# A change to a kernel

A Trainium2 kernel in Tile. Each change is traced through the code before it is run; then its result is given, and at the end why.

## The inputs

From the reference program:

~~~python
D_MODEL = 2048
BATCH = 1
SEQ = 256
DEPTH = 2
N_MIXERS = 2
HEAD_DIM = 128
ROPE_THETA = 10000.0
NORM_EPS = 1e-6
D_FF = 4 * D_MODEL
Q_BLOCK = 128
NEG = -1e30
BIG = 1e30
NSA_HEADS = D_MODEL // HEAD_DIM
NSA_KV_HEADS = 4
NSA_GROUP = NSA_HEADS // NSA_KV_HEADS
CMP_BLOCK = 32
CMP_STRIDE = 16
CMP_HIDDEN = 2 * HEAD_DIM
SLC_BLOCK = 64
SLC_TOPN = 16
SLC_QCHUNK = 64
WIN = 512
NSA_IN = NSA_HEADS * HEAD_DIM + 6 * NSA_KV_HEADS * HEAD_DIM + 3 * NSA_HEADS
DIFF_HEADS = D_MODEL // (2 * HEAD_DIM)
DIFF_IN = 3 * DIFF_HEADS * 2 * HEAD_DIM
kernel_name = "hybrid_nsa_diffattn_sqrelu_adaln"
_drawn_inputs = setup_inputs
def setup_inputs(seed: int = 0) -> dict:
    key = jax.random.key(seed)
    ks = jax.random.split(key, 24)
    f32 = jnp.float32
    D, L = D_MODEL, DEPTH
    n_nsa = (DEPTH + 1) // 2
    n_diff = DEPTH // 2
    def nrm(k, shape, s):
        return jax.random.normal(k, shape, f32) * s
    x = nrm(ks[0], (BATCH, SEQ, D), 1.0)
    c = nrm(ks[1], (BATCH, D), 1.0)
    positions = (jax.random.randint(ks[2], (BATCH, 1), 0, 1024, dtype=jnp.int32)
                 + jnp.arange(SEQ, dtype=jnp.int32)[None, :])
    return {
        "x": x,
        "c": c,
        "positions": positions,
        "ada_w": nrm(ks[3], (L, D, 6 * D), 0.5 * D ** -0.5),
        "ada_b": nrm(ks[4], (L, 6 * D), 0.01),
        "attn_norm_g": 1.0 + nrm(ks[5], (L, D), 0.02),
        "mlp_norm_g": 1.0 + nrm(ks[6], (L, D), 0.02),
        "mlp_w1": nrm(ks[7], (L, D, D_FF), D ** -0.5),
        "mlp_w2": nrm(ks[8], (L, D_FF, D), D_FF ** -0.5),
        "nsa_w_in": nrm(ks[9], (n_nsa, D, NSA_IN), D ** -0.5),
        "nsa_w_out": nrm(ks[10], (n_nsa, NSA_HEADS * HEAD_DIM, D), (NSA_HEADS * HEAD_DIM) ** -0.5),
        "nsa_q_norm": 1.0 + nrm(ks[11], (n_nsa, HEAD_DIM), 0.02),
        "nsa_k_norm": 1.0 + nrm(ks[12], (n_nsa, 3, HEAD_DIM), 0.02),
        "nsa_cmp_pos": nrm(ks[13], (n_nsa, 2, CMP_BLOCK, HEAD_DIM), 0.1),
        "nsa_cmp_w1": nrm(ks[14], (n_nsa, 2, CMP_BLOCK, HEAD_DIM, CMP_HIDDEN), (CMP_BLOCK * HEAD_DIM) ** -0.5),
        "nsa_cmp_w2": nrm(ks[15], (n_nsa, 2, CMP_HIDDEN, HEAD_DIM), CMP_HIDDEN ** -0.5),
        "diff_w_in": nrm(ks[16], (n_diff, D, DIFF_IN), D ** -0.5),
        "diff_w_out": nrm(ks[17], (n_diff, DIFF_HEADS * 2 * HEAD_DIM, D), (DIFF_HEADS * 2 * HEAD_DIM) ** -0.5),
        "diff_q_norm": 1.0 + nrm(ks[18], (n_diff, HEAD_DIM), 0.02),
        "diff_k_norm": 1.0 + nrm(ks[19], (n_diff, HEAD_DIM), 0.02),
        "diff_lambda": nrm(ks[20], (n_diff, 4, HEAD_DIM), 0.1),
        "diff_sub_norm": 1.0 + nrm(ks[21], (n_diff, 2 * HEAD_DIM), 0.02),
    }
def setup_inputs(seed=0):
    import zlib
    import numpy as np
    out = dict(_drawn_inputs(seed))
    spreads = {}
    factors = {'attn_norm_g': 8.0,
     'mlp_norm_g': 4.423,
     'nsa_q_norm': 8.0,
     'nsa_k_norm': 8.0,
     'nsa_cmp_pos': 6.113,
     'diff_q_norm': 8.0,
     'diff_k_norm': 8.0,
     'diff_sub_norm': 8.0}
    for name, (base, spread) in spreads.items():
        noise = np.random.default_rng([zlib.crc32(name.encode()), seed]).standard_normal(out[name].shape)
        drawn = base * np.exp(spread * noise) if base else spread * noise
        out[name] = __import__('jax').numpy.asarray(drawn.astype(out[name].dtype))
    for name, factor in factors.items():
        out[name] = (out[name] * factor).astype(out[name].dtype)
    return out
~~~

## The kernel

This version passes the check below.

~~~python
import math
from contextlib import ExitStack
import numpy as np
import concourse.bacc as bacc
import concourse.bass as bass
import concourse.tile as tile
from concourse import mybir
from concourse.bass_utils import run_bass_kernel_spmd
F32 = mybir.dt.float32
F32R = mybir.dt.float32r
BF16 = mybir.dt.bfloat16
I32 = mybir.dt.int32
AF = mybir.ActivationFunctionType
ALU = mybir.AluOpType
PSUM = bass.MemoryType.PSUM
P = 128
T = 256
TT = T // P
D = 2048
KT = D // P
DFF = 8192
DEPTH = 2
HP_OFF = 0
DH = 128
HALF = DH // 2
EPS = 1e-6
THETA = 10000.0
NEG = -1e30
HEADS = 16
GROUPS = 4
CMP_BLOCK = 32
CMP_STRIDE = 16
NCMP = (T - CMP_BLOCK) // CMP_STRIDE + 1
LAM_INIT = 0.8 - 0.6 * math.exp(-0.3 * 1)
GATE_PAD = 128
WS_COLS = 3 * 512 + GATE_PAD
NVEC = 6 * KT
SM_C = 0
SM_B = SM_C + KT
SM_AG = SM_B + DEPTH * NVEC
SM_MG = SM_AG + DEPTH * KT
SM_POS = SM_MG + DEPTH * KT
SM_SUB = SM_POS + 2 * CMP_BLOCK
SM_N = SM_SUB + 2
ROW_Q, ROW_KC, ROW_KS, ROW_KW, ROW_DQ, ROW_DK, ROW_LAM = 0, 1, 2, 3, 4, 5, 6
CO_ID, CO_INV, CO_RM, CO_M0 = 0, 128, 192, 193
CO_N = CO_M0 + 288
def build(nc, a):
    with tile.TileContext(nc) as tc, ExitStack() as ctx:
        emit(ctx, tc, nc, a)
def emit(ctx, tc, nc, a):
    pool = lambda name, **kw: ctx.enter_context(tc.tile_pool(name=name, **kw))
    cst = pool("cst", bufs=1)
    xp = pool("xp", bufs=1)
    actp = pool("actp", bufs=8)
    rawp = pool("rawp", bufs=5)
    adap = pool("adap", bufs=3)
    whp = pool("whp", bufs=3)
    wlp = pool("wlp", bufs=3)
    kvp = pool("kvp", bufs=1)
    sm = pool("sm", bufs=2)
    wkp = pool("wkp", bufs=1)
    mmp = pool("mmp", bufs=4, space=PSUM)
    sdp = pool("sdp", bufs=4, space=PSUM)
    V, S, G, TE = nc.vector, nc.scalar, nc.gpsimd, nc.tensor
    def act(out, in_, func=AF.Copy, **kw):
        S.activation(out=out, in_=in_, func=func, **kw)
    def tt(out, in0, in1, op):
        V.tensor_tensor(out=out, in0=in0, in1=in1, op=op)
    def stt(out, in0, scalar, in1, op0, op1, **kw):
        V.scalar_tensor_tensor(out, in0, scalar, in1, op0=op0, op1=op1, **kw)
    def ts(out, in0, s1, s2, op0, op1=None):
        if op1 is None:
            V.tensor_scalar(out, in0, s1, None, op0=op0)
        else:
            V.tensor_scalar(out, in0, s1, s2, op0=op0, op1=op1)
    def sd(name):
        return sdp.tile([P, 512], F32, tag="sd", name=name)
    smallT = cst.tile([P, SM_N], F32, name="smallT")
    nc.scalar.dma_start(smallT, a["smallT"])
    co = cst.tile([P, CO_M0], F32, name="co")
    nc.scalar.dma_start(co, a["consts"][:, :CO_M0])
    posi = cst.tile([P, 3], I32, name="posi")
    nc.scalar.dma_start(posi, a["posT"])
    xT = xp.tile([P, KT, T], F32, name="xT")
    for q in range(4):
        nc.scalar.dma_start(xT[:, q * 4:(q + 1) * 4, :], a["xT"][:, q * 4:(q + 1) * 4, :])
    ident = co[:, CO_ID:CO_ID + P]
    ones = cst.tile([P, P], F32, name="ones")
    V.memset(ones, 1.0)
    nhalf = cst.tile([P, 8], F32, name="nhalf")
    V.memset(nhalf, -0.5)
    maskb = cst.tile([P, 288], BF16, name="maskb")
    with tc.tile_pool(name="mkp", bufs=1) as mkp:
        mk = mkp.tile([P, 288], F32, name="mk")
        nc.scalar.dma_start(mk, a["consts"][:, CO_M0:CO_N])
        V.tensor_copy(maskb, mk)
    identb = cst.tile([P, P], BF16, name="identb")
    V.tensor_copy(identb, ident)
    mask0 = maskb[:, 0:272]
    maskA = maskb[:, 272:288]
    causal = maskb[:, 0:P]
    rowmask = co[:16, CO_RM:CO_RM + 1]
    cbc = cst.tile([P, D], F32, name="cbc")
    cs = cst.tile([P, KT], F32, name="cs")
    cT = smallT[:, SM_C:SM_C + KT]
    act(cs, cT, AF.Exp, scale=-1.0)
    ts(cs, cs, 1.0, None, ALU.add)
    V.reciprocal(cs, cs)
    tt(cs, cs, cT, ALU.mult)
    for q in range(4):
        ps = sd("cps")
        for j in range(4):
            dg = sm.tile([P, P], F32, tag="dg", name="dg", bufs=1)
            ts(dg, ident, cs[:, q * 4 + j:q * 4 + j + 1], None, ALU.mult)
            TE.matmul(ps[:, j * P:(j + 1) * P], ones, dg, start=True, stop=True)
        act(cbc[:, q * 512:(q + 1) * 512], ps)
    adaacc = {}
    mod = cst.tile([P, DEPTH, 6, KT], F32, name="mod")
    bT = smallT[:, SM_B:SM_B + DEPTH * NVEC].rearrange("p (l v) -> p l v", l=DEPTH)
    last_load = [None]
    def acc_tile(l, vec):
        if (l, vec) not in adaacc:
            adaacc[l, vec] = sm.tile([P, KT, 2], F32, tag="adaacc", name="adaacc", bufs=3)
        return adaacc[l, vec]
    def ada_tile(l, vec, kt):
        e = vec * KT + kt
        for j in range(2):
            r = adap.tile([P, 1024], F32, tag="ada", name="adaraw")
            if last_load[0] is not None:
                with tc.issue_after(last_load[0]):
                    nc.sync.dma_start(r, a["adaT"][l, e, :, j * 1024:(j + 1) * 1024])
            else:
                nc.sync.dma_start(r, a["adaT"][l, e, :, j * 1024:(j + 1) * 1024])
            stt(r, r, 1.0, cbc[:, j * 1024:(j + 1) * 1024], ALU.mult, ALU.mult,
                accum_out=acc_tile(l, vec)[:, kt, j:j + 1])
    def ada_one(l, vec, kt):
        e = vec * KT + kt
        ac = acc_tile(l, vec)
        stt(mod[:, l, vec, kt:kt + 1], ac[:, kt, 0:1], bT[:, l, e:e + 1], ac[:, kt, 1:2], ALU.add, ALU.add)
    def ada_vec(l, vec):
        e = vec * KT
        m = mod[:, l, vec, :]
        tt(m, acc_tile(l, vec)[:, :, 0], acc_tile(l, vec)[:, :, 1], ALU.add)
        tt(m, m, bT[:, l, e:e + KT], ALU.add)
    ada_q = []
    for l in range(DEPTH):
        for vec in range(6):
            if (l, vec) in ((0, 0), (0, 1)):
                continue
            for kt in range(KT):
                ada_q.append((l, vec, kt))
    ada_pos = [0]
    ada_credit = [0.0]
    def ada_step(rate):
        ada_credit[0] += rate
        while ada_credit[0] >= 1.0 - 1e-9 and ada_pos[0] < len(ada_q):
            l, vec, kt = ada_q[ada_pos[0]]
            ada_tile(l, vec, kt)
            ada_pos[0] += 1
            ada_credit[0] -= 1.0
            if kt == KT - 1:
                ada_vec(l, vec)
    def ada_until(l, vec):
        while ada_pos[0] < len(ada_q) and ada_q[ada_pos[0]][:2] <= (l, vec):
            ada_credit[0] = 0.0
            ada_step(1.0)
    def split(raw, n=1024):
        with tc.high_priority(offset=HP_OFF):
            return split_(raw, n)
    def split_(raw, n=1024):
        H = whp.tile([P, 1024], F32R, tag="wh", name="wH")
        L = wlp.tile([P, 1024], F32R, tag="wl", name="wL")
        act(H[:, :n], raw[:, :n])
        tt(L[:, :n], raw[:, :n], H[:, :n].bitcast(F32), ALU.subtract)
        return H, L
    def load(src, n=1024):
        raw = rawp.tile([P, 1024], F32, tag="raw", name="raw")
        with tc.high_priority(offset=HP_OFF):
            last_load[0] = nc.sync.dma_start(raw[:, :n], src).ins
        return raw
    def act_tile(name):
        return actp.tile([P, 2, 4, T], F32R, tag="act", name=name)
    def xs_mm(ps, tiles, kt, t, H, L, off, n, first, last):
        at = tiles[kt // 4]
        xh = at[:, 0, kt % 4, t * P:(t + 1) * P]
        xl = at[:, 1, kt % 4, t * P:(t + 1) * P]
        TE.matmul(ps, xh, H[:, off:off + n], start=first, stop=False)
        TE.matmul(ps, xh, L[:, off:off + n], start=False, stop=False)
        TE.matmul(ps, xl, H[:, off:off + n], start=False, stop=last)
    def ws_mm(ps, tiles, kt, H, L, off, first, last):
        at = tiles[kt // 4]
        xh = at[:, 0, kt % 4, :]
        xl = at[:, 1, kt % 4, :]
        TE.matmul(ps, H[:, off:off + P], xh, start=first, stop=False)
        TE.matmul(ps, H[:, off:off + P], xl, start=False, stop=False)
        TE.matmul(ps, L[:, off:off + P], xh, start=False, stop=last)
    def mm_tile(name):
        return mmp.tile([P, 512], F32, tag="mm", name=name)
    def xs_group(name, srcs, tiles, rate):
        ps = [mm_tile(f"{name}{t}") for t in range(TT)]
        for u in range(4):
            for hf in range(2):
                H, L = split(load(srcs(u)[:, hf * 1024:(hf + 1) * 1024]))
                for j in range(2):
                    kt = u * 4 + hf * 2 + j
                    for t in range(TT):
                        xs_mm(ps[t], tiles, kt, t, H, L, j * 512, 512, kt == 0, kt == KT - 1)
            ada_step(rate)
        return ps
    def ws_group(name, srcs, tiles, rate):
        ps = [mm_tile(f"{name}{t}") for t in range(2)]
        for u in range(4):
            for hf in range(2):
                H, L = split(load(srcs(u)[:, hf * 1024:(hf + 1) * 1024]))
                for j in range(2):
                    kt = u * 4 + hf * 2 + j
                    for n in range(4):
                        ws_mm(ps[n // 2][:, (n % 2) * T:(n % 2 + 1) * T], tiles, kt, H, L,
                              j * 512 + n * P, kt == 0 and n % 2 == 0, kt == KT - 1 and n % 2 == 1)
            ada_step(rate)
        return ps
    class Stats:
        def __init__(self):
            self.acc = None
        def add(self, kt):
            if self.acc is None:
                self.t = wkp.tile([P, 3, T], F32, tag="PT", name="nst", bufs=2)
                self.acc = self.t[:, 0, :]
                act(self.acc, xT[:, kt, :], AF.Square)
                return
            sq = sm.tile([P, T], F32, tag="nsq", name="nsq")
            act(sq, xT[:, kt, :], AF.Square)
            tt(self.acc, self.acc, sq, ALU.add)
        def rstd(self):
            ps = sd("nps")
            TE.matmul(ps[:, :T], ones, self.acc, start=True, stop=True)
            v = self.t[:, 1, :]
            ts(v, ps[:, :T], 1.0 / D, EPS, ALU.mult, ALU.add)
            y = sm.tile([P, T], F32, tag="nsq", name="ny")
            act(y, v, AF.Ln)
            act(y, y, AF.Exp, scale=-0.5)
            u = sm.tile([P, T], F32, tag="nsq", name="nu")
            stt(u, y, -0.5, v, ALU.mult, ALU.mult)
            tt(u, u, y, ALU.mult)
            r = self.t[:, 2, :]
            stt(r, u, 1.5, y, ALU.add, ALU.mult)
            return r
    def modulate(tiles, kt, rstd, A, sh):
        t = sm.tile([P, T], F32, tag="nsq", name="nt")
        stt(t, xT[:, kt, :], A, rstd, ALU.mult, ALU.mult)
        H = tiles[kt // 4][:, 0, kt % 4, :]
        act(H, t, AF.Identity, bias=sh)
        stt(tiles[kt // 4][:, 1, kt % 4, :], t, sh, H.bitcast(F32), ALU.add, ALU.subtract)
    Amod = cst.tile([P, DEPTH, 2, KT], F32, name="Amod")
    ag = smallT[:, SM_AG:SM_AG + DEPTH * KT].rearrange("p (l k) -> p l k", l=DEPTH)
    mg = smallT[:, SM_MG:SM_MG + DEPTH * KT].rearrange("p (l k) -> p l k", l=DEPTH)
    def make_A(l, which):
        stt(Amod[:, l, which, :], mod[:, l, 1 if which == 0 else 4, :], 1.0,
            (ag if which == 0 else mg)[:, l, :], ALU.add, ALU.mult)
    st = Stats()
    for kt in range(KT):
        st.add(kt)
    rstd = st.rstd()
    inv = co[:, CO_INV:CO_INV + HALF]
    trc = cst.tile([P, 3, HALF], F32, name="trc")
    trs = cst.tile([P, 3, 2, HALF], F32, name="trs")
    def trig():
        with tc.tile_pool(name="trp", bufs=1) as tp:
            pf = tp.tile([P, 3], F32, name="pf")
            V.tensor_copy(pf, posi)
            ang = tp.tile([P, 3, HALF], F32, name="ang")
            for i in range(3):
                ts(ang[:, i, :], inv, pf[:, i:i + 1], None, ALU.mult)
            magic = 1.5 * 2.0 ** 23
            kf = tp.tile([P, 3, HALF], F32, name="kf")
            ts(kf, ang, 1.0 / (2 * math.pi), magic, ALU.mult, ALU.add)
            ts(kf, kf, magic, None, ALU.subtract)
            kh = tp.tile([P, 3, HALF], F32, name="kh")
            ts(kh, kf, 2.0 ** -11, magic, ALU.mult, ALU.add)
            ts(kh, kh, magic, 2.0 ** 11, ALU.subtract, ALU.mult)
            tt(kf, kf, kh, ALU.subtract)
            p1 = 6.28125
            p2 = float(np.float32(round((2 * math.pi - p1) * 2 ** 22) / 2 ** 22))
            p3 = float(np.float32(2 * math.pi - p1 - p2))
            for p in (p1, p2, p3):
                stt(ang, kh, -p, ang, ALU.mult, ALU.add)
                stt(ang, kf, -p, ang, ALU.mult, ALU.add)
            pi = 3.1415925
            ts(ang, ang, pi, -pi, ALU.min, ALU.max)
            act(trs[:, :, 1, :], ang, AF.Sin)
            ts(trs[:, :, 0, :], trs[:, :, 1, :], -1.0, None, ALU.mult)
            stt(ang, ang, -1.0, ang, ALU.mult, ALU.max)
            ts(ang, ang, -1.0, math.pi / 2, ALU.mult, ALU.add)
            act(trc, ang, AF.Sin)
    trig()
    def rope_table(row, lo, n, name):
        rb = sm.tile([P, 2, HALF], F32, tag="rb", name="rb", bufs=1)
        nc.scalar.dma_start(rb.rearrange("p a b -> p (a b)"),
                            a["rows"][:, row * DH:(row + 1) * DH].to_broadcast([P, DH]))
        tab = cst.tile([P, 2, 2, 2, HALF], F32, tag="tab", name=name, bufs=2)
        c, s = tab[:, 0, 0:n], tab[:, 1, 0:n]
        tt(c, trc[:, lo:lo + n].unsqueeze(2).to_broadcast([P, n, 2, HALF]),
           rb.unsqueeze(1).to_broadcast([P, n, 2, HALF]), ALU.mult)
        for hh in range(2):
            tt(s[:, :, hh, :], trs[:, lo:lo + n, hh, :],
               rb[:, 1 - hh, :].unsqueeze(1).to_broadcast([P, n, HALF]), ALU.mult)
        return (tab[:, 0].rearrange("p t h e -> p t (h e)"), tab[:, 1])
    def sumsq(src, n, name):
        ss = sm.tile([P, 4], F32, tag="ss", name=name, bufs=4)
        for h in range(n):
            jk = sm.tile([P, DH], F32, tag="jk", name="jk", bufs=1)
            act(jk[:src.shape[0], :], src[:, h, :], AF.Square, accum_out=ss[:src.shape[0], h:h + 1])
        return ss
    def rope(dst, src, tab, t, n, np_=P):
        C, Sn = tab
        t2 = sm.tile([P, 4, DH], F32, tag="t2", name="t2", bufs=1)
        tt(dst, src, C[:np_, t].unsqueeze(1).to_broadcast([np_, n, DH]), ALU.mult)
        for hh in range(2):
            tt(t2[:np_, :n, hh * HALF:(hh + 1) * HALF], src[:, :, (1 - hh) * HALF:(2 - hh) * HALF],
               Sn[:np_, t, hh].unsqueeze(1).to_broadcast([np_, n, HALF]), ALU.mult)
        tt(dst, dst, t2[:np_, :n], ALU.add)
    def k_norm_rope(src, tab, t, n, np_=P):
        ss = sumsq(src, n, "kss")
        r = sm.tile([P, 4], F32, tag="ss", name="krs", bufs=4)
        ts(r[:np_, :n], ss[:np_, :n], 1.0 / DH, EPS, ALU.mult, ALU.add)
        G.tensor_tensor(out=r[:np_, :n], in0=r[:np_, :n], in1=nhalf[:np_, :n], op=ALU.pow)
        kn = sm.tile([P, 4, DH], F32, tag="qr", name="kn")
        for h in range(n):
            act(kn[:np_, h, :], src[:, h, :], AF.Copy, scale=r[:np_, h:h + 1])
        kr = sm.tile([P, 4, DH], F32, tag="qr", name="kr")
        rope(kr[:np_, :n], kn[:np_, :n], tab, t, n, np_)
        return kr
    def q_norm_rope(src, tab, t):
        ss = sumsq(src, 4, "qss")
        qs = sm.tile([P, 2, 4], F32, tag="qs", name="qs", bufs=4)
        ts(qs[:, 0], ss, EPS * DH, None, ALU.add)
        G.tensor_tensor(out=qs[:, 0], in0=qs[:, 0], in1=nhalf[:, :4], op=ALU.pow)
        ts(qs[:, 1], qs[:, 0], -1.0, None, ALU.mult)
        qr = sm.tile([P, 4, DH], F32, tag="qr", name="qr")
        rope(qr, src, tab, t, 4)
        return qr, qs
    def transpose4(src):
        ps = sd("tps")
        for h in range(4):
            TE.transpose(ps[:, h * P:(h + 1) * P], src[:, h, :], ident)
        return ps.rearrange("p (h t) -> p h t", h=4)
    def w_out_phase(name, src, tiles, l, rate):
        stn = Stats()
        for nb in range(4):
            ps = ws_group(f"{name}{nb}_", lambda u: src[nb, u], tiles, rate)
            if nb == 0:
                ada_until(l, 2)
            for n in range(4):
                kt = nb * 4 + n
                stt(xT[:, kt, :], ps[n // 2][:, (n % 2) * T:(n % 2 + 1) * T], mod[:, l, 2, kt:kt + 1],
                    xT[:, kt, :], ALU.mult, ALU.add)
                stn.add(kt)
        return stn
    def mlp(l, stn, rates, final):
        ada_until(l, 4)
        make_A(l, 1)
        r = stn.rstd()
        h2 = [act_tile(f"h2_{l}_{i}") for i in range(4)]
        for kt in range(KT):
            modulate(h2, kt, r, Amod[:, l, 1, kt:kt + 1], mod[:, l, 3, kt:kt + 1])
        stx = Stats()
        for c in range(4):
            hid = [act_tile(f"hd_{l}_{c}_{i}") for i in range(4)]
            for nb in range(4):
                ps = ws_group(f"m1_{l}_{c}_{nb}_", lambda u: a["w1"][l, c * 4 + nb, u], h2, rates[c == 0])
                for b in range(2):
                    rl = sm.tile([P, 512], F32, tag="qr", name="rl")
                    act(rl, ps[b], AF.Relu)
                    sq = sm.tile([P, 512], F32, tag="pp", name="sq", bufs=4)
                    act(sq, rl, AF.Square)
                    kt = nb * 4 + b * 2
                    H = hid[nb][:, 0, b * 2:b * 2 + 2, :]
                    act(H, sq.rearrange("p (a t) -> p a t", a=2))
                    tt(hid[nb][:, 1, b * 2:b * 2 + 2, :], sq.rearrange("p (a t) -> p a t", a=2),
                       H.bitcast(F32), ALU.subtract)
            if c == 0:
                ada_until(l, 5)
            for nb in range(4):
                ps = ws_group(f"m2_{l}_{c}_{nb}_", lambda u: a["w2"][l, c, nb, u], hid, rates[0])
                for n in range(4):
                    kt = nb * 4 + n
                    stt(xT[:, kt, :], ps[n // 2][:, (n % 2) * T:(n % 2 + 1) * T],
                        mod[:, l, 5, kt:kt + 1], xT[:, kt, :], ALU.mult, ALU.add)
                    if c == 3 and not final:
                        stx.add(kt)
                if c == 3 and final:
                    nc.scalar.dma_start(a["out"][:, nb * 4:(nb + 1) * 4, :], xT[:, nb * 4:(nb + 1) * 4, :])
        return stx
    h = [act_tile(f"h_{i}") for i in range(4)]
    kT = kvp.tile([P, GROUPS, 528], F32, tag="kT", name="kT")
    Vt = kvp.tile([P, TT, 2, 512], F32, tag="Vt", name="Vt")
    vcmp = cst.tile([16, GROUPS, DH], F32, name="vcmp")
    gate = cst.tile([P, TT, 48], F32, name="gate")
    kcT = [actp.tile([P, GROUPS, 272], F32, tag="act", name=f"kcT{i}") for i in range(2)]
    for i in range(2):
        V.memset(kcT[i][:, :, 256:272], 0.0)
    ps_c = [[mm_tile(f"psc{i}{b}") for b in range(2)] for i in range(2)]
    ps_v = [sd(f"psv{t}") for t in range(TT)]
    ps_g = sd("psg")
    for kt in range(KT):
        ada_tile(0, 1, kt)
        ada_tile(0, 0, kt)
        ada_one(0, 1, kt)
        ada_one(0, 0, kt)
        stt(Amod[:, 0, 0, kt:kt + 1], mod[:, 0, 1, kt:kt + 1], 1.0, ag[:, 0, kt:kt + 1], ALU.add, ALU.mult)
        H, L = split(load(a["ws"][kt, :, :1024]))
        H2, L2 = split(load(a["ws"][kt, :, 1024:], WS_COLS - 1024), WS_COLS - 1024)
        modulate(h, kt, rstd, Amod[:, 0, 0, kt:kt + 1], mod[:, 0, 0, kt:kt + 1])
        f, la = kt == 0, kt == KT - 1
        for i in range(2):
            for n in range(4):
                ws_mm(ps_c[i][n // 2][:, (n % 2) * T:(n % 2 + 1) * T], h, kt, H, L, i * 512 + n * P, f and n % 2 == 0,
                      la and n % 2 == 1)
        for t in range(TT):
            xs_mm(ps_v[t], h, kt, t, H2, L2, 0, 512, f, la)
        ws_mm(ps_g[:, :T], h, kt, H2, L2, 512, f, la)
    for i in range(2):
        for b in range(2):
            act(kcT[i][:, b * 2:b * 2 + 2, 0:T], ps_c[i][b].rearrange("p (g t) -> p g t", g=2))
    for t in range(TT):
        act(Vt[:, t, 0, :], ps_v[t])
    gT = wkp.tile([P, T], F32, tag="PcT", name="gT", bufs=2)
    act(gT[:48, :], ps_g[:48, :T])
    for t in range(TT):
        ps = sd("gps")
        TE.transpose(ps[:, :48], gT[:48, t * P:(t + 1) * P], ident[:48, :48])
        act(gate[:, t, :], ps[:, :48], AF.Exp, scale=-1.0)
    ts(gate, gate, 1.0, None, ALU.add)
    V.reciprocal(gate, gate)
    tab_c = rope_table(ROW_KC, 2, 1, "tab_c")
    posE = smallT[:, SM_POS:SM_POS + 2 * CMP_BLOCK]
    w2c = wkp.tile([P, 2, 2, DH], F32, tag="qT", name="w2c", bufs=1)
    nc.scalar.dma_start(w2c, a["cw2"])
    for i in range(2):
        hp = sd("hidps")
        kv = kcT[i].rearrange("p g (n l) -> p l g n", l=CMP_STRIDE)
        for lu in range(4):
            raws = [load(a["cw1"][i, lu, :, q * 1024:(q + 1) * 1024]) for q in range(2)]
            bl = actp.tile([P, 8, 4, 16], F32, tag="act", name="bl")
            l0 = lu * 8
            n0 = l0 // CMP_STRIDE
            tt(bl, kv[:, l0 % CMP_STRIDE:l0 % CMP_STRIDE + 8, :, n0:n0 + 16],
               posE[:, i * CMP_BLOCK + l0:i * CMP_BLOCK + l0 + 8].unsqueeze(2).unsqueeze(3)
               .to_broadcast([P, 8, 4, 16]), ALU.add)
            for j in range(8):
                TE.matmul(hp[:64, :256], bl[:, j].rearrange("p g n -> p (g n)"),
                          raws[j // 4][:, j % 4 * 256:(j % 4 + 1) * 256], start=(l0 + j == 0), stop=(l0 + j == 31))
            ada_step(0.7)
        e = wkp.tile([64, 256], F32, tag="PcT", name="he", bufs=2)
        act(e, hp[:64, :256], AF.Exp, scale=-1.0)
        ts(e, e, 1.0, None, ALU.add)
        V.reciprocal(e, e)
        tt(e, hp[:64, :256], e, ALU.mult)
        tp = sd("htp")
        for f in range(2):
            TE.transpose(tp[:, f * 64:(f + 1) * 64], e[:, f * P:(f + 1) * P], ident[:64, :64])
        if i == 0:
            hT = wkp.tile([P, 2, 64], F32, tag="PcT", name="hT", bufs=2)
            V.tensor_copy(hT, tp[:, :128].rearrange("p (f n) -> p f n", f=2))
            kp = sd("kcp")
            for f in range(2):
                TE.matmul(kp[:64, :DH], hT[:, f, :], w2c[:, 0, f, :], start=(f == 0), stop=(f == 1))
            kr = k_norm_rope(kp[:64, :DH].unsqueeze(1), tab_c, 0, 1, 64)
            kq = sd("kcq")
            TE.transpose(kq[:, :64], kr[:64, 0, :], ident[:64, :64])
            V.tensor_copy(kT[:, :, 256:272], kq[:, :64].rearrange("p (g n) -> p g n", g=4))
        else:
            hT = wkp.tile([P, 2, 64], F32, tag="PcT", name="hTv", bufs=2)
            V.tensor_copy(hT, tp[:, :128].rearrange("p (f n) -> p f n", f=2))
            vp = sd("vcp")
            for g in range(4):
                for f in range(2):
                    TE.matmul(vp[:16, g * DH:(g + 1) * DH], hT[:, f, g * 16:(g + 1) * 16], w2c[:, 1, f, :],
                              start=(f == 0), stop=(f == 1))
            ts(vcmp.rearrange("p g d -> p (g d)"), vp[:16, :], rowmask, None, ALU.mult)
    tab_ks = rope_table(ROW_KS, 0, 2, "tab_ks")
    tab_kw = rope_table(ROW_KW, 0, 2, "tab_kw")
    NR = 0.8
    blocks = a["wi"]
    for bi, tab, offs in ((0, tab_ks, (128, 0)), (1, tab_kw, (272, 400))):
        ps = xs_group(f"k{bi}_", lambda u: blocks[bi, u], h, NR)
        for t in range(TT):
            kr = k_norm_rope(ps[t].rearrange("p (g d) -> p g d", g=4), tab, t, 4)
            tp = transpose4(kr)
            act(kT[:, :, offs[t]:offs[t] + P], tp)
    ps = xs_group("vw_", lambda u: blocks[2, u], h, NR)
    for t in range(TT):
        act(Vt[:, t, 1, :], ps[t])
    tab_q = rope_table(ROW_Q, 0, 2, "tab_q")
    o = []
    for g in range(GROUPS):
        ps = xs_group(f"q{g}_", lambda u: blocks[3 + g, u], h, NR)
        qT = wkp.tile([P, 4, TT, P], F32, tag="qT", name="qT", bufs=1)
        qss = []
        for t in range(TT):
            qr, qs = q_norm_rope(ps[t].rearrange("p (g d) -> p g d", g=4), tab_q, t)
            qss.append(qs)
            tp = transpose4(qr)
            act(qT[:, :, t, :], tp)
        og = act_tile(f"o_{g}")
        o.append(og)
        for r in range(4):
            hd = g * 4 + r
            kg = kT[:, g]
            Pt = []
            for t in range(TT):
                s1 = sd("sc1")
                Pm = sm.tile([P, 528], F32, tag="pp", name="Pm", bufs=4)
                mx = sm.tile([P, 3], F32, tag="mx", name="mx", bufs=4)
                su = sm.tile([P, 3], F32, tag="mx", name="su", bufs=4)
                if t == 0:
                    TE.matmul(s1[:, :272], qT[:, r, t, :], kg[:, 128:400], start=True, stop=False)
                    TE.matmul(s1[:, :272], identb, mask0, start=False, stop=True)
                    segs = ((2, s1[:, 144:272], Pm[:, 0:128]), (1, s1[:, 0:128], Pm[:, 128:256]),
                            (0, s1[:, 128:144], Pm[:, 512:528]))
                else:
                    s2 = sd("sc2")
                    TE.matmul(s1[:, :272], qT[:, r, t, :], kg[:, 0:272], start=True, stop=False)
                    TE.matmul(s1[:, 0:128], identb, causal, start=False, stop=False)
                    TE.matmul(s1[:, 256:272], identb, maskA, start=False, stop=True)
                    TE.matmul(s2[:, :256], qT[:, r, t, :], kg[:, 272:528], start=True, stop=False)
                    TE.matmul(s2[:, 128:256], identb, causal, start=False, stop=True)
                    segs = ((2, s2[:, 0:256], Pm[:, 256:512]), (1, s1[:, 0:256], Pm[:, 0:256]),
                            (0, s1[:, 256:272], Pm[:, 512:528]))
                for b, src, _ in segs:
                    V.tensor_reduce(out=mx[:, b:b + 1], in_=src, axis=mybir.AxisListType.X, op=ALU.max)
                ts(mx, mx, qss[t][:, 1, r:r + 1], None, ALU.mult)
                for b, src, dst in segs:
                    act(dst, src, AF.Exp, scale=qss[t][:, 0, r:r + 1], bias=mx[:, b:b + 1],
                        accum_out=su[:, b:b + 1])
                V.reciprocal(su, su)
                tt(su, su, gate[:, t, hd:hd + 33:16], ALU.mult)
                for b, _, dst in segs:
                    ts(dst, dst, su[:, b:b + 1], None, ALU.mult)
                Pt.append(Pm)
            PT = wkp.tile([P, 2, 384], F32, tag="PT", name="PT", bufs=2)
            PcT = wkp.tile([16, TT, P], F32, tag="PcT", name="PcT", bufs=2)
            for br in range(2):
                pp = sd("ptps")
                if br == 0:
                    srcs = (Pt[0][:, 128:256], Pt[1][:, 128:256], Pt[1][:, 0:128])
                else:
                    srcs = (Pt[0][:, 0:128], Pt[1][:, 256:384], Pt[1][:, 384:512])
                for j, s_ in enumerate(srcs):
                    TE.transpose(pp[:, j * P:(j + 1) * P], s_, ident)
                TE.transpose(pp[:16, 384:512], Pt[br][:, 512:528], ident)
                if br == 0:
                    act(PT[:, br, :], pp[:, :384])
                else:
                    V.tensor_copy(PT[:, br, :], pp[:, :384])
                V.tensor_copy(PcT[:, br, :], pp[:16, 384:512])
            ops = sd("ops")
            for br in range(2):
                TE.matmul(ops[:, 0:T], Vt[:, 0, br, g * DH:(g + 1) * DH], PT[:, br, 0:T],
                          start=(br == 0), stop=False)
                TE.matmul(ops[:, P:T], Vt[:, 1, br, g * DH:(g + 1) * DH], PT[:, br, T:384],
                          start=False, stop=False)
            TE.matmul(ops[:, 0:T], vcmp[:, g, :], PcT.rearrange("p a b -> p (a b)"), start=False, stop=True)
            act(og[:, 0, r, :], ops[:, 0:T])
            tt(og[:, 1, r, :], ops[:, 0:T], og[:, 0, r, :].bitcast(F32), ALU.subtract)
    stn = w_out_phase("nwo", a["nwo"], o, 0, NR)
    stx = mlp(0, stn, (0.3, 1.0), False)
    ada_until(1, 1)
    make_A(1, 0)
    r = stx.rstd()
    h1 = [act_tile(f"h1_{i}") for i in range(4)]
    for kt in range(KT):
        modulate(h1, kt, r, Amod[:, 1, 0, kt:kt + 1], mod[:, 1, 0, kt:kt + 1])
    tab_dq = rope_table(ROW_DQ, 0, 2, "tab_dq")
    tab_dk = rope_table(ROW_DK, 0, 2, "tab_dk")
    lamb = sm.tile([P, 4, DH], F32, tag="t2", name="lamb", bufs=1)
    nc.scalar.dma_start(lamb.rearrange("p a b -> p (a b)"),
                        a["rows"][:, ROW_LAM * DH:(ROW_LAM + 4) * DH].to_broadcast([P, 4 * DH]))
    lamt = cst.tile([P, 4], F32, name="lamt")
    lj = sm.tile([P, DH], F32, tag="jk", name="lj", bufs=1)
    for i in range(2):
        stt(lj, lamb[:, 2 * i, :], 1.0, lamb[:, 2 * i + 1, :], ALU.mult, ALU.mult,
            accum_out=lamt[:, i:i + 1])
    act(lamt[:, 0:2], lamt[:, 0:2], AF.Exp)
    tt(lamt[:, 2:3], lamt[:, 0:1], lamt[:, 1:2], ALU.subtract)
    ts(lamt[:, 3:4], lamt[:, 2:3], LAM_INIT, -1.0, ALU.add, ALU.mult)
    nlam = lamt[:, 3:4]
    subg = cst.tile([P, 2], F32, name="subg")
    ts(subg, smallT[:, SM_SUB:SM_SUB + 2], 1.0 - LAM_INIT, None, ALU.mult)
    DR = 0.75
    od = []
    for g in range(4):
        ps = xs_group(f"dv{g}_", lambda u: a["di"][g * 3, u], h1, DR)
        vd = kvp.tile([P, TT, 512], F32, tag="Vt", name="vd", bufs=1)
        for t in range(TT):
            act(vd[:, t, :], ps[t])
        kd = kvp.tile([P, 4, TT, P], F32, tag="kT", name="kd", bufs=1)
        ps = xs_group(f"dk{g}_", lambda u: a["di"][g * 3 + 1, u], h1, DR)
        for t in range(TT):
            kr = k_norm_rope(ps[t].rearrange("p (g d) -> p g d", g=4), tab_dk, t, 4)
            act(kd[:, :, t, :], transpose4(kr))
        ps = xs_group(f"dq{g}_", lambda u: a["di"][g * 3 + 2, u], h1, DR)
        qT = wkp.tile([P, 4, TT, P], F32, tag="qT", name="dqT", bufs=1)
        qss = []
        for t in range(TT):
            qr, qs = q_norm_rope(ps[t].rearrange("p (g d) -> p g d", g=4), tab_dq, t)
            qss.append(qs)
            act(qT[:, :, t, :], transpose4(qr))
        og = act_tile(f"od_{g}")
        od.append(og)
        for hh in range(2):
            aT = wkp.tile([P, 2, 384], F32, tag="PT", name="aT", bufs=2)
            aps = sd("aps")
            for t in range(TT):
                n = (t + 1) * P
                s = sd("dsc").rearrange("p (c k) -> p c k", c=2)
                for c in range(2):
                    TE.matmul(s[:, c, :n], qT[:, hh * 2 + c, t, :],
                              kd[:, hh * 2 + c].rearrange("p t k -> p (t k)")[:, :n],
                              start=True, stop=False)
                    TE.matmul(s[:, c, t * P:n], identb, causal, start=False, stop=True)
                mx = sm.tile([P, 3], F32, tag="mx", name="dmx", bufs=4)
                su = sm.tile([P, 3], F32, tag="mx", name="dsu", bufs=4)
                V.tensor_reduce(out=mx[:, 0:2], in_=s[:, :, :n], axis=mybir.AxisListType.X, op=ALU.max)
                tt(mx[:, 0:2], mx[:, 0:2], qss[t][:, 1, hh * 2:hh * 2 + 2], ALU.mult)
                Pm = sm.tile([P, 2, T], F32, tag="pp", name="dPm", bufs=4)
                for c in range(2):
                    act(Pm[:, c, :n], s[:, c, :n], AF.Exp, scale=qss[t][:, 0, hh * 2 + c:hh * 2 + c + 1],
                        bias=mx[:, c:c + 1], accum_out=su[:, c:c + 1])
                V.reciprocal(su[:, 0:2], su[:, 0:2])
                tt(su[:, 1:2], su[:, 1:2], nlam, ALU.mult)
                ts(Pm[:, 1, :n], Pm[:, 1, :n], su[:, 1:2], None, ALU.mult)
                stt(Pm[:, 0, :n], Pm[:, 0, :n], su[:, 0:1], Pm[:, 1, :n], ALU.mult, ALU.add)
                for j in range(t + 1):
                    TE.transpose(aps[:, (t + j) * P:(t + j + 1) * P], Pm[:, 0, j * P:(j + 1) * P], ident)
            V.tensor_copy(aT[:, 0, :], aps[:, :384])
            ops = sd("dops").rearrange("p (t e) -> p t e", t=2)
            TE.matmul(ops[:, 0, :], aT[:, 0, 0:P], vd[:, 0, hh * T:(hh + 1) * T], start=True, stop=True)
            for j in range(2):
                TE.matmul(ops[:, 1, :], aT[:, 0, (1 + j) * P:(2 + j) * P], vd[:, j, hh * T:(hh + 1) * T],
                          start=(j == 0), stop=(j == 1))
            ss = sm.tile([P, 4], F32, tag="ss", name="dss", bufs=4)
            on = sm.tile([P, TT, T], F32, tag="pp", name="on", bufs=4)
            for t in range(TT):
                act(on[:, t, :], ops[:, t, :], AF.Square, accum_out=ss[:, t:t + 1])
            ts(ss[:, 0:2], ss[:, 0:2], 1.0 / T, EPS, ALU.mult, ALU.add)
            G.tensor_tensor(out=ss[:, 2:4], in0=ss[:, 0:2], in1=nhalf[:, 0:2], op=ALU.pow)
            for t in range(TT):
                act(on[:, t, :], ops[:, t, :], AF.Copy, scale=ss[:, 2 + t:3 + t])
            tp = sd("otp").rearrange("p (e t) -> p e t", e=2)
            for e in range(2):
                for t in range(TT):
                    TE.transpose(tp[:, e, t * P:(t + 1) * P], on[:, t, e * P:(e + 1) * P], ident)
            for e in range(2):
                Hd = og[:, 0, hh * 2 + e, :]
                act(Hd, tp[:, e, :], AF.Copy, scale=subg[:, e:e + 1])
                stt(og[:, 1, hh * 2 + e, :], tp[:, e, :], subg[:, e:e + 1], Hd.bitcast(F32),
                    ALU.mult, ALU.subtract)
    stn = w_out_phase("dwo", a["dwo"], od, 1, DR)
    mlp(1, stn, (0.3, 1.0), True)
    ada_until(DEPTH - 1, 5)
def c_(v):
    return np.ascontiguousarray(v)
def kernel(x, c, positions, ada_w, ada_b, attn_norm_g, mlp_norm_g, mlp_w1, mlp_w2,
           nsa_w_in, nsa_w_out, nsa_q_norm, nsa_k_norm, nsa_cmp_pos, nsa_cmp_w1, nsa_cmp_w2,
           diff_w_in, diff_w_out, diff_q_norm, diff_k_norm, diff_lambda, diff_sub_norm):
    f = lambda v: np.asarray(v)
    (x, c, positions, ada_w, ada_b, attn_norm_g, mlp_norm_g, mlp_w1, mlp_w2, nsa_w_in, nsa_w_out,
     nsa_q_norm, nsa_k_norm, nsa_cmp_pos, nsa_cmp_w1, nsa_cmp_w2, diff_w_in, diff_w_out, diff_q_norm,
     diff_k_norm, diff_lambda, diff_sub_norm) = [f(v) for v in (
         x, c, positions, ada_w, ada_b, attn_norm_g, mlp_norm_g, mlp_w1, mlp_w2, nsa_w_in, nsa_w_out,
         nsa_q_norm, nsa_k_norm, nsa_cmp_pos, nsa_cmp_w1, nsa_cmp_w2, diff_w_in, diff_w_out, diff_q_norm,
         diff_k_norm, diff_lambda, diff_sub_norm)]
    def fm(v):
        return v.reshape(-1, P).T
    def units(w):
        k, n = w.shape
        return c_(w.reshape(k // 512, 4, P, n // 512, 512).transpose(3, 0, 2, 1, 4).reshape(
            n // 512, k // 512, P, 2048))
    ins = {}
    ins["xT"] = c_(x[0].T.reshape(KT, P, T).transpose(1, 0, 2))
    ins["smallT"] = c_(np.concatenate(
        [fm(c[0]), fm(ada_b.reshape(-1)), fm(attn_norm_g.reshape(-1)), fm(mlp_norm_g.reshape(-1)),
         nsa_cmp_pos[0].reshape(2 * CMP_BLOCK, DH).T, fm(diff_sub_norm[0])], axis=1))
    ins["rows"] = c_(np.concatenate(
        [nsa_q_norm[0], nsa_k_norm[0].reshape(-1), diff_q_norm[0], diff_k_norm[0],
         diff_lambda[0].reshape(-1)])[None, :])
    cpos = positions[0][np.minimum(CMP_STRIDE * (np.arange(P) % 16) + CMP_BLOCK - 1, T - 1)]
    ins["posT"] = c_(np.stack([positions[0, :P], positions[0, P:], cpos], axis=1))
    ins["adaT"] = c_(ada_w.transpose(0, 2, 1).reshape(DEPTH, NVEC, P, D))
    wi = nsa_w_in[0]
    q_, kc, vc, ks, vs, kw, vw, ga = np.split(wi, [2048, 2560, 3072, 3584, 4096, 4608, 5120], axis=1)
    ins["ws"] = c_(np.concatenate(
        [kc, vc, vs, ga, np.zeros((D, GATE_PAD - 48), np.float32)], axis=1).reshape(KT, P, WS_COLS))
    ins["wi"] = units(np.concatenate([ks, kw, vw, q_], axis=1))
    ins["nwo"] = units(nsa_w_out[0])
    dq, dk, dv = np.split(diff_w_in[0], 3, axis=1)
    ins["di"] = units(np.concatenate(
        [m[:, i * 512:(i + 1) * 512] for i in range(4) for m in (dv, dk, dq)], axis=1))
    ins["dwo"] = units(diff_w_out[0])
    ins["w1"] = c_(np.stack([units(mlp_w1[l]) for l in range(DEPTH)]))
    ins["w2"] = c_(np.stack([np.stack([units(mlp_w2[l, i * 2048:(i + 1) * 2048]) for i in range(4)])
                             for l in range(DEPTH)]))
    ins["cw1"] = c_(nsa_cmp_w1[0].reshape(2, 4, 8, DH, 256).transpose(0, 1, 3, 2, 4).reshape(2, 4, DH, 2048))
    ins["cw2"] = c_(nsa_cmp_w2[0].reshape(2, 2, P, DH).transpose(2, 0, 1, 3))
    qi = np.arange(P)
    caus = np.where(qi[None, :] <= qi[:, None], 0.0, NEG)
    def cmask(t):
        n = np.arange(16)
        tok = qi[:, None] + t * P
        m = np.where((CMP_STRIDE * n + CMP_BLOCK - 1)[None, :] <= tok, 0.0, NEG)
        m[:, NCMP] = np.where(tok[:, 0] < CMP_BLOCK - 1, 0.0, NEG)
        return m
    inv = (THETA ** (-np.arange(HALF) / HALF)).astype(np.float32)
    ins["consts"] = c_(np.concatenate(
        [np.eye(P), np.broadcast_to(inv, (P, HALF)), (np.arange(P) < NCMP)[:, None],
         caus, cmask(0), caus, cmask(1)], axis=1).astype(np.float32))
    nc = bacc.Bacc("TRN2", target_bir_lowering=False, num_devices=1)
    a = {n: nc.dram_tensor(n, list(v.shape), mybir.dt.from_np(v.dtype), kind="ExternalInput").ap()
         for n, v in ins.items()}
    a["out"] = nc.dram_tensor("out_xT", [P, KT, T], F32, kind="ExternalOutput").ap()
    build(nc, a)
    nc.finalize() if not nc.is_finalized() else None
    res = run_bass_kernel_spmd(nc, [ins], core_ids=[0])
    o = res.results[0]["out_xT"]
    return c_(np.asarray(o).transpose(1, 0, 2).reshape(D, T).T)[None]
~~~

## The check

Each version is built for the chip and then run in the instruction-level simulator with its race detector on. The run must end, and the outputs must be finite and agree with the reference within bounds. A version can fail by a data race, a semaphore race, a deadlock, NaN or inf, wrong values, a read of memory that it has not written, or a refusal by the build. The simulator fills memory that was never written with NaN and refuses most reads of bytes that still belong to an earlier tile. Tile gives a tile its slot at its first write; tiles of one tag take their slots in the order in which the code first writes them, while other ready work may be reordered; a deadlock over slots is found when the kernel is built.

## Change 1, to the kernel above

~~~diff
--- before.py
+++ after.py
@@ -21,6 +21,8 @@
 DFF = 8192
 DEPTH = 2
 HP_OFF = 0
+PS_MM, PS_SD, PS_SC = 4, 1, 3
+NEARLY = 2
 DH = 128
 HALF = DH // 2
 EPS = 1e-6
@@ -60,8 +62,9 @@
     kvp = pool("kvp", bufs=1)
     sm = pool("sm", bufs=2)
     wkp = pool("wkp", bufs=1)
-    mmp = pool("mmp", bufs=4, space=PSUM)
-    sdp = pool("sdp", bufs=4, space=PSUM)
+    mmp = pool("mmp", bufs=PS_MM, space=PSUM)
+    sdp = pool("sdp", bufs=PS_SD, space=PSUM)
+    scp = pool("scp", bufs=PS_SC, space=PSUM) if PS_SC else sdp
     V, S, G, TE = nc.vector, nc.scalar, nc.gpsimd, nc.tensor
     def act(out, in_, func=AF.Copy, **kw):
         S.activation(out=out, in_=in_, func=func, **kw)
@@ -76,6 +79,8 @@
             V.tensor_scalar(out, in0, s1, s2, op0=op0, op1=op1)
     def sd(name):
         return sdp.tile([P, 512], F32, tag="sd", name=name)
+    def sc(name):
+        return scp.tile([P, 512], F32, tag="sc" if PS_SC else "sd", name=name)
     smallT = cst.tile([P, SM_N], F32, name="smallT")
     nc.scalar.dma_start(smallT, a["smallT"])
     co = cst.tile([P, CO_M0], F32, name="co")
@@ -208,9 +213,8 @@
                         xs_mm(ps[t], tiles, kt, t, H, L, j * 512, 512, kt == 0, kt == KT - 1)
             ada_step(rate)
         return ps
-    def ws_group(name, srcs, tiles, rate):
-        ps = [mm_tile(f"{name}{t}") for t in range(2)]
-        for u in range(4):
+    def ws_part(ps, srcs, tiles, rate, us):
+        for u in us:
             for hf in range(2):
                 H, L = split(load(srcs(u)[:, hf * 1024:(hf + 1) * 1024]))
                 for j in range(2):
@@ -219,6 +223,9 @@
                         ws_mm(ps[n // 2][:, (n % 2) * T:(n % 2 + 1) * T], tiles, kt, H, L,
                               j * 512 + n * P, kt == 0 and n % 2 == 0, kt == KT - 1 and n % 2 == 1)
             ada_step(rate)
+    def ws_group(name, srcs, tiles, rate):
+        ps = [mm_tile(f"{name}{t}") for t in range(2)]
+        ws_part(ps, srcs, tiles, rate, range(4))
         return ps
     class Stats:
         def __init__(self):
@@ -347,10 +354,16 @@
         return ps.rearrange("p (h t) -> p h t", h=4)
     def w_out_phase(name, src, tiles, l, rate):
         stn = Stats()
+        early = [[mm_tile(f"{name}{nb}_{t}") for t in range(2)] for nb in range(NEARLY)]
+        for nb in range(NEARLY):
+            ws_part(early[nb], lambda u: src[nb, u], tiles, rate, range(3))
+        ada_until(l, 2)
         for nb in range(4):
-            ps = ws_group(f"{name}{nb}_", lambda u: src[nb, u], tiles, rate)
-            if nb == 0:
-                ada_until(l, 2)
+            if nb < NEARLY:
+                ps = early[nb]
+                ws_part(ps, lambda u: src[nb, u], tiles, rate, range(3, 4))
+            else:
+                ps = ws_group(f"{name}{nb}_", lambda u: src[nb, u], tiles, rate)
             for n in range(4):
                 kt = nb * 4 + n
                 stt(xT[:, kt, :], ps[n // 2][:, (n % 2) * T:(n % 2 + 1) * T], mod[:, l, 2, kt:kt + 1],
@@ -401,7 +414,7 @@
     for i in range(2):
         V.memset(kcT[i][:, :, 256:272], 0.0)
     ps_c = [[mm_tile(f"psc{i}{b}") for b in range(2)] for i in range(2)]
-    ps_v = [sd(f"psv{t}") for t in range(TT)]
+    ps_v = [sc(f"psv{t}") for t in range(TT)]
     ps_g = sd("psg")
     for kt in range(KT):
         ada_tile(0, 1, kt)
@@ -510,7 +523,7 @@
             kg = kT[:, g]
             Pt = []
             for t in range(TT):
-                s1 = sd("sc1")
+                s1 = sc("sc1")
                 Pm = sm.tile([P, 528], F32, tag="pp", name="Pm", bufs=4)
                 mx = sm.tile([P, 3], F32, tag="mx", name="mx", bufs=4)
                 su = sm.tile([P, 3], F32, tag="mx", name="su", bufs=4)
@@ -520,7 +533,7 @@
                     segs = ((2, s1[:, 144:272], Pm[:, 0:128]), (1, s1[:, 0:128], Pm[:, 128:256]),
                             (0, s1[:, 128:144], Pm[:, 512:528]))
                 else:
-                    s2 = sd("sc2")
+                    s2 = sc("sc2")
                     TE.matmul(s1[:, :272], qT[:, r, t, :], kg[:, 0:272], start=True, stop=False)
                     TE.matmul(s1[:, 0:128], identb, causal, start=False, stop=False)
                     TE.matmul(s1[:, 256:272], identb, maskA, start=False, stop=True)
@@ -614,7 +627,7 @@
             aps = sd("aps")
             for t in range(TT):
                 n = (t + 1) * P
-                s = sd("dsc").rearrange("p (c k) -> p c k", c=2)
+                s = sc("dsc").rearrange("p (c k) -> p c k", c=2)
                 for c in range(2):
                     TE.matmul(s[:, c, :n], qT[:, hh * 2 + c, t, :],
                               kd[:, hh * 2 + c].rearrange("p t k -> p (t k)")[:, :n],
~~~

### Trace

1. The diff in order.
 - New constants `PS_MM, PS_SD, PS_SC = 4, 1, 3` and `NEARLY = 2`.
 - PSUM pools: `mmp` 4 slots, `sdp` cut from 4 to 1, new `scp` with 3, and helper `sc(name)` of [128, 512] F32, tag "sc".
 - `ws_group` is split into `ws_part(ps, srcs, tiles, rate, us)` and a wrapper over `range(4)`.
 - `w_out_phase`: four "mm" tiles in `early`, units 0..2 of nb 0 and 1 first, `ada_until(l, 2)` next, then unit 3 inside the nb loop.
 - `ps_v`, `s1`, `s2` and the `dsc` tile move to `sc`.

2. PSUM space. One [128, 512] F32 tile is 2048 bytes per partition, one bank. 4 + 1 + 3 = 8 banks, and the Trainium skill's PSUM page gives eight of 2 KiB. The total fits exactly. No SBUF tile is added.

3. Names. `PS_SC` is 3, so `scp` is a real pool. Nothing in `emit` assigns `sc`, `sd` or `early` to another value; the diff attention assigns `s`, a different name. `ws_part` is defined before both callers run. The lambdas over `nb` are called inside the same trip, so `src[nb, u]` reads the intended block.

4. Does any stretch need two "sd" tiles live when only one slot exists? The setup comes first. `cps`, q = 0..3: four matmuls, one `act` to `cbc`, released before the next. `nps` ends with `ts(v, ps[:, :T], ...)`. `psg` is first written at kt = 0 and held to `act(gT[:48, :], ps_g[:48, :T])`. In the 16 trips between, the other PSUM tiles are `ps_c` (four mm) and `ps_v` (two sc); `modulate` uses none. `gps` reads `gT` and so follows the release of `psg`; each of its two trips ends at the `Exp`.

5. Compression, i = 0. `hp` takes the slot for 32 matmuls, and its last read is `tt(e, hp[:64, :256], e, ALU.mult)`. `htp` transposes that `e`, so the release comes first. `hT` copies `htp` out before `kp` is written from `hT`. `kp` is read by `sumsq` and by the `kn` activation; `kq` transposes `kr`, which is computed from `kn`. Here too the old tile's last reader precedes the new tile's first writer. `kq` goes out through `V.tensor_copy(kT[:, :, 256:272], ...)`. For i = 1, `hp`, `htp`, `vp` form the same chain, `vp` ending at the `vcmp` multiply. No pair overlaps.

6. NSA attention. `transpose4(kr)` and `transpose4(qr)` are each drained by one `act`. Per head, t = 0 takes one sc tile and t = 1 takes two, three in all, equal to the slots. Even if none were freed early, the third fits; each is released after its `Exp`. `ptps` for br = 0 is drained by `act(PT...)` and the `PcT` copy before br = 1 writes. `ops` is written from `PT` and `PcT`, after both, and drained by `act(og...)` and `tt(og...)`. The slot never has a holder waiting on its successor.

7. Diff attention is the tighter place: does `aps` stay live across another sd request? `aps = sd("aps")` is first written by the t = 0 transpose and held through t = 1 to `V.tensor_copy(aT[:, 0, :], aps[:, :384])`. The score tile inside the t loop used to be sd; with one slot, t = 1 would have waited on `aps`, whose release needs t = 1. The diff makes it `sc("dsc")`, so that cycle is absent. Then `dops` follows `aT`. `otp` transposes `on`, and its first transpose needs `on[:, 0]` only, but slot release waits for `act(on[:, t, :], ops[:, t, :], AF.Copy, ...)` at t = 1, which does not depend on `otp`. `otp` is drained by `act(Hd...)` and `stt`. `transpose4` tiles in the k and q sections are drained in place.

8. "mm" slots in `w_out_phase`. The early tiles are first written in order [0][0], [0][1], [1][0], [1][1], which fills 4 slots. The preceding mm tiles are the two of the last `xs_group`, freed by `q_norm_rope`, which needs nothing from the early work. nb = 0 finishes unit 3 in its own banks and frees two with its four `stt`; nb = 2 then takes them, and nb = 3 takes those of nb = 1. No fifth tile is needed before nb = 0 can finish, because unit 3 of nb = 0 writes an old tile.

9. Do the H/L, raw or activation slots create a cycle? Early units read `tiles[0..2]`. Unit 3 reads the last `og`, whose attention is earlier in the code and uses no wh, wl or raw slot. Splits that run ahead can wait for it, but nothing it needs waits for them. `actp` holds four `o` tiles; `h` is finished after the last q group, as its slots require for `h2`.

10. Accumulation flags across the split. Bank `ps[0]`, kt = 0, n = 0 has start True and clears the bank's bits; n = 1 has start False, finds clear bits and overwrites its columns 256..511. Units 1 and 2 cover kt 4..11 with start False. Unit 3 covers kt 12..15; n = 1 and 3 at kt = 15 carry stop. Between unit 2 and unit 3 of nb = 0 the tensor engine writes nb = 1's banks, which are others. The Trainium skill's PSUM page confines `first_mm` clearing to the output's bank, so the held partial sums keep their bits. Each kt is added once: 0..11 then 12..15.

11. Modulation order. `ada_until(l, 2)` comes before any `stt` reading `mod[:, l, 2, kt:kt + 1]`, and the queue walks (l, vec, kt) in fixed order, ending each vector with `ada_vec`. Six early `ada_step` calls at 0.8 give at most four or five more tiles before it. Progress past vec 2 is harmless, since later vectors own other `mod` slices. At most two `adaacc` tiles overlap against 3 slots. The ada loads stay behind an already issued `last_load`; that load's raw slot does not depend on them.

12. `stn.add(kt)` still follows the update of `xT[:, kt, :]`, so the "PT" tile of the norm is first written after the last head's `PT`. Its reads and order are as the code states, with two slots.

13. Operands: each new PSUM tile is written by matmul and read by vector or scalar; GpSimd's `pow` touches only SBUF tiles.

14. Forecast: no fault follows from the steps. The riskiest new access is the single sd slot held by `aps` across t = 0 and 1, closed by `s = sc("dsc")`. Second is the partial sums of `early`, closed by four separate mm banks and start only at kt = 0. A pass is expected.

Verdict before the run: it passes the check (chance of passing: 93 in 100).

### Result

The version passed the check.

## Why change 1 passed

A near version deadlocked:

~~~text
DeadlockException: Deadlock detected!
Tile psc11_283 (needed by I-338, InstMatmult from kernel.py::200) is waiting for a slot of tag 'mm' of pool 'mmp' (bufs=3); all of that tag's slots are held by psc00_280, psc01_281, psc10_282.
Tile wH_440 (needed by I-442, InstActivation from kernel.py::70) is waiting for a slot of tag 'wh' of pool 'whp' (bufs=3); all of that tag's slots are held by wH_306, wH_370, wH_434.
Tile rb_2160 (needed by I-2161, InstDMACopy from kernel.py::306) is waiting for a slot of tag 'rb' (without tag= or offset=, a tile's tag is its name) of pool 'sm' (bufs=1); all of that tag's slots are held by rb_1538.
[cut]
~~~

From that version to this one:

~~~diff
--- before.py
+++ after.py
@@ -22,5 +22,5 @@
 DEPTH = 2
 HP_OFF = 0
-PS_MM, PS_SD, PS_SC = 3, 5, 0
+PS_MM, PS_SD, PS_SC = 4, 1, 3
 NEARLY = 2
 DH = 128
~~~

The change rebuilds the PSUM budget, and the easiest break is a tile that stays live until a later tile of its tag is written. In the opening `for kt in range(KT)` loop, `ps_c` keeps four "mm" banks accumulating from `kt == 0` to the last trip, and none is read before the loop ends. `PS_MM, PS_SD, PS_SC = 4, 1, 3` gives exactly four.

The near version had 3, 5, 0. Its message says `psc11_283` waits for 'mm' (bufs=3), held by `psc00_280`, `psc01_281` and `psc10_282`. The waits of `wH_440` and `rb_2160` are likely consequences; for `wH_440`, stalled matmuls keep their weight slots. Its "sd" pool was ample: two `ps_v` and one `ps_g` against five.

`early` also keeps four "mm" tiles partly summed. With three slots it would likely stall again (not run). With four, unit 3 of nb 0 writes a bank already held.

The single "sd" slot works because `ps_v` moved to `sc`, leaving only `ps_g` there during the loop, and `s = sc("dsc")` keeps scores off the slot `aps` holds from t = 0 to t = 1. Other "sd" tiles have their last reader before the next first write.

The deciding rule, from the message and the code, is that simultaneously live tiles of a tag must not exceed its bufs. 4 + 1 + 3 = 8 banks matches the Trainium skill's PSUM page.

The trace in hindsight. Steps 4, 7 and 8 decided it. Step 4 records `ps_c` as "four mm" beside the four slots of step 1, but spends its effort on "sd"; it never says outright that all four live tiles exactly fill the pool, which is where the near version stopped. Step 8 does make that comparison for `early`. Recounted: six early `ada_step` calls at 0.8 add 4.8, so four or five tiles; unit 3 covers kt 12..15; the banks total 8. The pass settles the slot questions of steps 4 to 9 for this build, and the split accumulation of step 10 in the simulator; for the chip, step 10 rests on the skill's zero-region rule.

To carry over. When a change redistributes PSUM slots between tags or opens accumulation groups early, count for each tag the tiles written before the first of them can be released, including in loops the change leaves alone, and compare with that tag's bufs.
